# A change to a kernel

A Trainium2 kernel in Tile. Each change is traced through the code before it is run; then its result is given, and at the end why.

## The inputs

From the reference program:

~~~python
D_MODEL = 1024
BATCH = 1
SEQ = 256
DEPTH = 2
GRID_W = 64
CTX_LEN = 256
HEAD_DIM = 64
ROPE_BASE = 10000.0
EPS = 1e-6
NA_HEADS = 8
NA_WIN_ROWS = 8
NA_WIN_COLS = 16
NA_QCOLS = 16
NA_KCOLS = 32
NA_WIDTH = NA_HEADS * HEAD_DIM
SSM_HEADS = 16
SSM_HEADDIM = 64
SSM_D_INNER = SSM_HEADS * SSM_HEADDIM
SSM_STATE = 128
SSM_GROUPS = 2
SSM_CONV = 5
SSM_CONV_CH = SSM_D_INNER + 2 * SSM_GROUPS * SSM_STATE
SCAN_CHUNK = 128
SWA_HEADS = 8
SWA_KV_HEADS = 2
SWA_WINDOW = 128
SWA_BLOCK = 128
SWA_Q = SWA_HEADS * HEAD_DIM
SWA_KV = SWA_KV_HEADS * HEAD_DIM
RET_HEADS = 8
RET_QK_DIM = 64
RET_V_DIM = 128
RET_QK = RET_HEADS * RET_QK_DIM
RET_V = RET_HEADS * RET_V_DIM
EVEN_IN = 3 * NA_WIDTH + SSM_D_INNER + SSM_CONV_CH + 2 * SSM_HEADS
EVEN_OUT = NA_WIDTH + SSM_D_INNER
ODD_IN = SWA_Q + 2 * SWA_KV + 2 * RET_QK + 2 * RET_V
ODD_OUT = SWA_Q + RET_V
D_FF = 2816
N_EXPERTS = 8
TOP_K = 2
D_FF_EXPERT = 3584
kernel_name = "hybrid_diffusion_prefix_backbone"
~~~

The reference program's inputs, by name, type and shape:

~~~text
x: float32 [1, 256, 1024]
c: float32 [1, 1024]
ctx: float32 [1, 256, 1024]
c_ctx: float32 [1024]
ada_w: float32 [2, 1024, 6144]
ada_b: float32 [2, 6144]
norm_attn_g: float32 [2, 1024]
norm_ffn_g: float32 [2, 1024]
ev_w_in: float32 [1, 1024, 4128]
ev_w_out: float32 [1, 1536, 1024]
na_rpb: float32 [1, 8, 15, 31]
ssm_conv_w: float32 [1, 5, 1, 1536]
ssm_conv_b: float32 [1, 1536]
ssm_dt_bias: float32 [1, 2, 16]
ssm_a_log: float32 [1, 2, 16]
ssm_d: float32 [1, 16]
ssm_norm_g: float32 [1, 1024]
ffn_w1: float32 [1, 1024, 2816]
ffn_w3: float32 [1, 1024, 2816]
ffn_w2: float32 [1, 2816, 1024]
od_w_in: float32 [1, 1024, 3840]
od_w_out: float32 [1, 1536, 1024]
swa_sink: float32 [1, 8]
ret_log_decay: float32 [1, 2, 8]
ret_gn_g: float32 [1, 1024]
ret_gn_b: float32 [1, 1024]
moe_router: float32 [1, 1024, 8]
moe_w1: float32 [1, 8, 1024, 3584]
moe_w3: float32 [1, 8, 1024, 3584]
moe_w2: float32 [1, 8, 3584, 1024]
final_g: float32 [1024]
~~~

## The kernel

This version passes the check below. Parts that the changes do not touch are left out, as marked.

~~~python
import math
from contextlib import ExitStack
import numpy as np
import concourse.bass as bass
import concourse.tile as tile
from concourse import mybir
from concourse._compat import with_exitstack
F32 = mybir.dt.float32
F32R = mybir.dt.float32r
I32 = mybir.dt.int32
AF = mybir.ActivationFunctionType
ALU = mybir.AluOpType
AX = mybir.AxisListType
PSUM = bass.MemoryType.PSUM
P = 128
# ... lines 16 to 22 left out
def _const_tables():
# ... lines 24 to 37 left out
    groups = {
        "ca": [("ident", p == r), ("ones", np.ones((P, P))), ("ult", p < r)],
        "ct": [("tle", p <= r), ("tge", p >= r), ("ugt", p > r)],
# ... lines 41 to 79 left out
    A["xt"] = xt.reshape(KD, P, 512).transpose(1, 0, 2)
    cc = np.zeros((P, KD, 32), np.float32)
    cc[:, :, 0] = _cols(c_ctx)
    cc[:, :, 1] = _cols(c[0])
    cc[:, 0, 16] = 1.0
    A["cc"] = cc
    aw = ada_w.reshape(2, KD, P, 3, 2, 2, 512)
    A["ada"] = aw[0].transpose(2, 0, 4, 1, 3, 5).reshape(3, KD, 2, P, 1024)[:2]
    A["ad4"] = aw[0, :, :, 2, 0].reshape(KD, P, 1024)
    ac = aw.reshape(2, 4, 2, P, 3, 2, 2, 512).transpose(0, 4, 6, 5, 1, 3, 2, 7).reshape(2, 3, 4, 4, P, 1024)
    A["adc"] = cat([ac[0, 2, 1::2], ac[1].reshape(12, 4, P, 1024)])
    vec = [_cols(ada_b[0]), _cols(ada_b[1]),
           _cols(norm_attn_g[0]), _cols(norm_attn_g[1]), _cols(norm_ffn_g[0]), _cols(norm_ffn_g[1]),
           _cols(final_g), _cols(ssm_norm_g[0]),
           _cols(ret_gn_g[0]), _cols(ret_gn_b[0]), _cols(ssm_conv_b[0]),
           ssm_conv_w[0, :, 0, :].reshape(5, 12, P).transpose(2, 1, 0).reshape(P, 60),
           _cols(cat([ssm_dt_bias[0].reshape(-1), np.zeros(96, np.float32)]))]
    ld = ret_log_decay[0]
    vec += [np.repeat(ld.reshape(2, 4, 2).transpose(2, 0, 1), 64, axis=0).reshape(P, 8)]
    A["vec"] = cat(vec, axis=1)
    rows = [ssm_a_log[0].reshape(-1), ssm_d[0], swa_sink[0], ld.reshape(-1)]
    A["row"] = cat(rows)[None, :]
    w = ev_w_in[0]
    q, k, v, z, xbc, dt = np.split(w, np.cumsum([512, 512, 512, 1024, 1536])[:].tolist(), axis=1)
    dtp = cat([dt, np.zeros((D, 96), np.float32)], axis=1)
    bx = _blocks(cat([q, k, dtp, xbc, z], axis=1))
    bx[:48] = bx[:48].reshape(3, 2, 2, 4, P, P).transpose(2, 0, 1, 3, 4, 5).reshape(48, P, P)
    A["evx"] = _tiles(bx)
    A["evv"] = v.reshape(4, 2, P, 512).transpose(0, 2, 1, 3).reshape(4, P, 1024)
    for i in range(3):
        A["evo%d" % i] = _tiles(_blocks(ev_w_out[0, 512 * i:512 * i + 512]))
    f = cat([ffn_w1[0].reshape(D, NF, 1, P), ffn_w3[0].reshape(D, NF, 1, P)], axis=2).reshape(D, 2 * NF * P)
    A["f13"] = _tiles(_blocks(f))
    A["f2"] = _tiles(_blocks(ffn_w2[0]))
    w = od_w_in[0]
    q, k, v, rq, rk, rv, rg = np.split(w, np.cumsum([512, 128, 128, 512, 512, 1024])[:].tolist(), axis=1)
    q = q.reshape(D, 2, 4, 64).transpose(0, 2, 1, 3).reshape(D, 512)
    A["odx"] = _tiles(_blocks(cat([k, rk[:, :2 * P], q, v, rk[:, 2 * P:], rq, rg], axis=1)))
    ov = rv.reshape(2, 4, P, 4, 256).transpose(3, 0, 2, 1, 4).reshape(8, P, 1024)
    A["odv"] = ov
    wo = od_w_out[0]
    wq = wo[:512].reshape(2, 4, 64, D).transpose(1, 0, 2, 3).reshape(512, D)
    A["ods"] = _tiles(_blocks(wq))
    A["odr"] = _tiles(_blocks(wo[512:]))
    q0 = np.arange(256)
    kc = np.arange(64)
    qr, qc = q0 // 64, q0 % 64
    c0 = np.clip(qc - 8, 0, 48)
    ok = (kc[None, :] >= c0[:, None]) & (kc[None, :] < c0[:, None] + 16)
    ci = np.clip(kc[None, :] - qc[:, None] + 15, 0, 30)
    dr = np.arange(4)[None, :] - qr[:, None] + 7
    b = na_rpb[0][:, dr[:, :, None], ci[:, None, :]]
    b = np.where(ok[None, :, None, :], b, np.float32(NEG))
    A["nab"] = b.reshape(8, 2, P, 256).transpose(0, 2, 1, 3).reshape(8, P, 512)
    A["rt"] = moe_router[0].reshape(KD, P, NE).transpose(1, 0, 2)
    m13 = cat([moe_w1[0].reshape(NE, 1, 2, 4, P, 7, 512), moe_w3[0].reshape(NE, 1, 2, 4, P, 7, 512)], axis=1)
    A["m13"] = m13.transpose(0, 5, 1, 2, 4, 3, 6).reshape(NE, 7, 4, P, 2048)
    m2 = moe_w2[0].reshape(NE, 7, 2, 2, P, 1024)
    A["m2"] = m2.transpose(0, 1, 2, 4, 3, 5).reshape(NE, 7, 2, P, 2048)
    return {k: np.ascontiguousarray(v, dtype=np.float32) for k, v in A.items()}
VOFF = {}
_o = 0
for _n, _w in (("adab0", 48), ("adab1", 48), ("ga0", 8), ("ga1", 8), ("gf0", 8), ("gf1", 8), ("fin", 8),
               ("sng", 8), ("rgg", 8), ("rgb", 8), ("cvb", 12), ("cvw", 60), ("dtb", 1), ("ldp", 8)):
    VOFF[_n] = (_o, _w)
    _o += _w
@with_exitstack
def tile_backbone(ctx: ExitStack, tc: tile.TileContext, A, out, upto=99, dbg=None):
    nc = tc.nc
    V, S, T, G = nc.vector, nc.scalar, nc.tensor, nc.gpsimd
    NPG, NHP, NW, NA = 22, 4, 3, 2
    GN0 = 5
# ... lines 152 to 158 stand in the diff
    FT = (0,) + (2, 1, 1) * 6 + (3, 3, 3)
    NSPC = 4
    PRO = (1, 3, 5, 7)
    ONG = ((0, 0), (0, 1))
    cp = ctx.enter_context(tc.tile_pool(name="cp", bufs=1))
    c1_guard = tc.tile_pool(name="c1", bufs=1)
    c1 = c1_guard.__enter__()
    ps_guard = tc.tile_pool(name="ps", bufs=1, space=PSUM)
    ps = [ps_guard.__enter__()]
    dr = ctx.enter_context(tc.tile_pool(name="dr", bufs=1, space=bass.MemoryType.DRAM))
    wp_guard = tc.tile_pool(name="wp", bufs=1)
    wp = wp_guard.__enter__()
    NB = {"mm": 2, "ax": 2, "pt": 2, "po": 1, "ada": 1}
    turn = []
    def bank(tag="mm"):
        if turn and tag == "ax":
            turn.append(turn.pop(0))
            tag = turn[0]
        return ps[0].tile([P, 512], F32, tag=tag, name="bk_" + tag, bufs=NB[tag])
    ca = cp.tile([P, A["ca"].shape[1]], F32, name="ca")
    vec = cp.tile([P, A["vec"].shape[1]], F32, name="vec")
    ct = c1.tile([P, A["ct"].shape[1]], F32, tag="ct", name="ct")
    row = c1.tile([P, A["row"].shape[1]], F32, name="row")
    scc = c1.tile([P, KD, 32], F32, tag="scc", name="scc")
    xT = cp.tile([P, KD, 512], F32, name="xT")
    mhalf = cp.tile([P, 16], F32, name="mhalf")
    rtw = cp.tile([P, KD, NE], F32, name="rtw")
    shr = cp.tile([P, NE], F32, name="shr")
    rst1 = cp.tile([P, 2], F32, name="rst1")
    rtp = cp.tile([P, 64], F32, name="rtp")
    logits = cp.tile([P, 16], F32, name="logits")
    G.memset(mhalf, -0.5)
    nc.sync.dma_start(scc, A["cc"])
    for i in range(2):
        nc.sync.dma_start(xT[:, 4 * i:4 * i + 4, :], A["xt"][:, 4 * i:4 * i + 4, :])
    nc.sync.dma_start(ca, A["ca"])
    nc.sync.dma_start(vec, A["vec"])
    held = {"ca": ca, "ct": ct}
    def C(n):
        g, o, w = _CW[n]
        return held[g][:, o:o + w]
    def vc(n):
        o, w = VOFF[n]
        return vec[:, o:o + w]
    ident, ones = C("ident"), C("ones")
    def dump(name, ap):
        if dbg is not None and name in dbg:
            nc.gpsimd.dma_start(dbg[name], ap)
    pool, pages = [None], [None]
    def hp(shape, name, dt=F32):
        return pool[0].tile(shape, dt, tag="hp", name=name, bufs=NHP)
    def pm_(shape):
        return pool[0].tile(shape, F32, tag="Pm", name="Pm", bufs=2)
    def sm_(shape, name):
        t = pool[0].tile([P, 32], F32, tag="sm", name=name, bufs=8)
        n = int(np.prod(shape))
        v = t[:, :n]
        if len(shape) == 2:
            v = v.rearrange("p (a b) -> p a b", a=shape[0])
        return v
    def pg(shape, name, dt=F32, tag="pg"):
        if tag == "pg":
            return pages[0].tile(shape, dt, tag=tag, name=name, bufs=NPG)
        return pool[0].tile(shape, dt, tag=tag, name=name, bufs={"pz": 8, "nab": 2}[tag])
    class Act:
        def __init__(self, n, name, dt=F32, nz=0):
            n = (n + 1) // 2
            self.pg = [pg([P, 2, 512], name, dt, "pz" if i >= n - nz else "pg") for i in range(n)]
        def __call__(self, k, a=0, b=512):
            return self.pg[k // 2][:, k % 2, a:b]
    def araw_tile(tag="araw"):
        return wp.tile([P, 1024], F32, tag=tag, name="araw", bufs=NA if tag == "araw" else NW)
    def split(hi, lo, src):
        a = S.activation(hi, src, AF.Copy)
        v = V.tensor_tensor(lo, src, hi.bitcast(F32), op=ALU.subtract)
# ... lines 234 to 254 left out
    def mm3(o, wh, wl, xh, xl, first, last):
        T.matmul(o, wh, xh, start=first, stop=False)
        T.matmul(o, wh, xl, start=False, stop=False)
        T.matmul(o, wl, xh, start=False, stop=last)
# ... lines 259 to 261 left out
    def ada_load(l, g, k, half, tag="araw"):
        raw = pg([P, 1024], "araw", F32, tag) if tag[0] == "p" else araw_tile(tag)
# ... lines 264 to 271 left out
    def ada_evac(pa, l, g, halves):
        n = 64 * len(halves)
        sb = hp([P, 512], "adas") if l and g else pool[0].tile([P, 512], F32, tag="nab", name="adas", bufs=2)
# ... lines 275 to 314 left out
    def ada_evac2(pa, l, parts):
        n = 32 * len(parts)
        sb = hp([P, 512], "adas")
# ... lines 318 to 395 left out
    def rstd(pst, n, scale, r=None):
        r = sm_([n], "rstd") if r is None else r
        V.tensor_scalar(r, pst, scale, EPS, op0=ALU.mult, op1=ALU.add)
        G.tensor_tensor(r, r, mhalf[:, :n], op=ALU.pow)
        return r
    def diag(r, n, dg=None):
        dg = hp([P, 4, P], "dg") if dg is None else dg
        V.tensor_tensor(dg[:, :n, :], ident[:, None, :].to_broadcast([P, n, P]),
                        r[:, :, None].to_broadcast([P, n, P]), op=ALU.mult)
        return dg[:, :n, :]
    def diag_bcast(o, r, n):
        T.matmul(o, ones, diag(r, n), start=True, stop=True)
    sqs = {}
    def norm_sq(s, k, fresh=True, hold=False):
# ... lines 410 to 413 left out
        else:
            sq = hp([P, 256], "sq")
# ... lines 416 to 430 left out
    def norm_apply(l, w, s, k, pb, hf):
        sh = 0 if w == 0 else 3
        r = slice(s * 256, s * 256 + 256)
        t = hp([P, 256], "nt")
        V.tensor_tensor(t, xT[:, k, r], pb, op=ALU.mult)
        if k % 2:
            S.activation(hf, t, AF.Identity, scale=gs[:, l, w, s, k:k + 1], bias=mcol(l, s, sh, k))
        else:
            V.tensor_scalar(hf, t, gs[:, l, w, s, k:k + 1], mcol(l, s, sh, k), op0=ALU.mult, op1=ALU.add)
    def norm_k(l, w, s, k, pb, hH, hL):
        hf = hp([P, 256], "nh")
# ... lines 442 to 453 left out
    def proj_mm(ws, m, K, xh, xl, pp, a, b, k0=0, k1=None, n=None):
        k1 = K if k1 is None else k1
        for k in range(k0, k1):
            wh, wl = ws.block(m * K + k)
            mm3(pp[:, a:b], wh, wl, xh(k, a, b), xl(k, a, b), k == 0, k == K - 1)
    def layer0():
# ... lines 460 to 464 left out
        for s in range(2):
            pbs.append(bp[:, s * 256:s * 256 + 256])
# ... lines 467 to 471 left out
        def evac_q(m, pp):
            if m < 4:
                S.activation(qH(m), pp, AF.Copy, scale=0.125)
                V.scalar_tensor_tensor(qL(m), pp, 0.125, qH(m).bitcast(F32), op0=ALU.mult, op1=ALU.subtract)
# ... lines 476 to 485 left out
        xn = [pg([P, 2, 512], "xn") for _ in range(4)]
        raws = [[ada_load(0, 0, k, 0, "pg") for k in range(KD)], []]
        ws.block(0)
        for k in range(KD):
            raws[1].append(ada_load(0, 0, k, 1, "pz"))
# ... lines 491 to 494 left out
        def first_norm(half):
# ... lines 496 to 502 left out
            for k in range(4 * half, 4 * half + 4):
                hf = pool[0].tile([P, 512], F32, tag="nab", name="hf", bufs=2)
                for s in range(2):
                    r = slice(s * 256, s * 256 + 256)
                    sc, sh = gs[:, 0, 0, s, k:k + 1], mcol(0, s, 0, k)
                    if s:
                        S.activation(hf[:, r], xn[k // 2][:, k % 2, r], AF.Identity, scale=sc, bias=sh)
# ... lines 510 to 550 left out
        def scores(os, t, q0, k0, k1):
            q, k = (q0, q0 + P), (k0, k1)
            for i, (a, b) in enumerate(((qH, kH), (qH, kL), (qL, kH))):
                for hh, o in enumerate(os):
                    rr = slice(hh * 64, hh * 64 + 64)
                    T.matmul(o, a(t, *q)[rr], b(t, *k)[rr], start=i == 0, stop=i == 2)
        def nattn():
            for t in range(4):
                po = bank("po")
                ptcs = []
                bias = [pool[0].tile([P, 2, 256], F32, tag="nab", name="nab", bufs=2) for _ in range(2)]
                for hh in range(2):
                    nc.sync.dma_start(bias[hh], A["nab"][2 * t + hh].rearrange("p (q k) -> p q k", q=2))
                for qt in range(2):
                    scs = [bank("ax") for _ in range(2)]
                    scores(scs, t, 256 + qt * P, 0, 512)
                    for hh, sc in enumerate(scs):
                        V.tensor_tensor(sc[:, 256:], sc[:, 256:], bias[hh][:, qt, :], op=ALU.add)
                        sm = sm_([4], "sm")
                        V.tensor_reduce(sm[:, 0:1], sc, axis=AX.X, op=ALU.max, negate=True)
                        Pm = pm_([P, 512])
                        S.activation(Pm, sc, AF.Exp, bias=sm[:, 0:1], accum_out=sm[:, 1:2])
                        V.reciprocal(sm[:, 2:3], sm[:, 1:2])
                        V.tensor_scalar(Pm, Pm, sm[:, 2:3], None, op0=ALU.mult)
                        pt = bank("pt")
                        for kt in range(4):
                            T.transpose(pt[:, kt * P:(kt + 1) * P], Pm[:, kt * P:(kt + 1) * P], ident)
                        S.copy(pts[hh][:, :, qt * P:(qt + 1) * P], pt.rearrange("p (t k) -> p t k", t=4))
                    yield
                scs = [bank("ax") for _ in range(2)]
                for qt in range(2):
                    scores([sc[:, qt * 256:qt * 256 + 256] for sc in scs], t, qt * P, 0, 256)
                for sc in scs:
                    sm = sm_([3, 2], "smc")
                    V.tensor_reduce(sm[:, 0, :], sc.rearrange("p (q k) -> p q k", q=2), axis=AX.X, op=ALU.max,
                                    negate=True)
                    Pm = pm_([P, 2, 256])
                    for qt in range(2):
                        S.activation(Pm[:, qt, :], sc[:, qt * 256:qt * 256 + 256], AF.Exp, bias=sm[:, 0, qt:qt + 1],
                                     accum_out=sm[:, 1, qt:qt + 1])
                    V.reciprocal(sm[:, 2, :], sm[:, 1, :])
                    V.tensor_tensor(Pm, Pm, sm[:, 2, :, None].to_broadcast([P, 2, 256]), op=ALU.mult)
                    pt = bank("pt")
                    for qt in range(2):
                        for kt in range(2):
                            T.transpose(pt[:, (kt * 2 + qt) * P:(kt * 2 + qt + 1) * P],
                                        Pm[:, qt, kt * P:(kt + 1) * P], ident)
                    PTc = hp([P, 2, 256], "PTc")
                    S.copy(PTc, pt.rearrange("p (k q) -> p k q", k=2))
                    ptcs.append(PTc)
                for c0, n, src in ((256, 4, pts), (0, 2, ptcs)):
                    for kt in range(n):
                        for i in range(2):
                            T.matmul(po[i * 64:i * 64 + 64, c0:c0 + 256],
                                     vt[:, kt, (2 * t + i) * 64:(2 * t + i) * 64 + 64], src[i][:, kt, :],
                                     start=kt == 0, stop=kt == n - 1)
                yield
                split(nH(t), nL(t), po)
        na_it = nattn()
        pp = proj(8)
        dtT = hp([P, 512], "dtT")
        S.activation(dtT, pp, AF.Identity, bias=vc("dtb"))
        pt = bank("pt")
        for c in range(4):
            T.transpose(pt[:, c * P:(c + 1) * P], dtT[:, c * P:(c + 1) * P], ident)
        dtp = pg([P, 8, 4, 32], "dtp")
        x, u, w1, ln, rc, dt, av, wd = [dtp[:, i] for i in range(8)]
        na = c1.tile([P, 32], F32, name="na")
        V.tensor_copy(x, pt.rearrange("p (c k) -> p c k", c=4)[:, :, 0:32])
        S.activation(u, x, AF.Abs)
        S.activation(u, u, AF.Exp, scale=-1.0)
        S.activation(na, row[:, 0:32], AF.Exp)
        V.tensor_scalar(w1, u, 1.0, None, op0=ALU.add)
        S.activation(ln, w1, AF.Ln)
        V.reciprocal(rc, w1)
        V.tensor_scalar(w1, w1, 1.0, None, op0=ALU.subtract)
        V.tensor_tensor(u, u, w1, op=ALU.subtract)
        V.tensor_tensor(u, u, rc, op=ALU.mult)
        V.tensor_tensor(ln, ln, u, op=ALU.add)
        V.scalar_tensor_tensor(dt, x, 0.0, ln, op0=ALU.max, op1=ALU.add)
        V.scalar_tensor_tensor(av, dt, -1.0, na[:, None, :].to_broadcast([P, 4, 32]), op0=ALU.mult, op1=ALU.mult)
        pst = bank("ax")
        psv = pst[:, :384].rearrange("p (c k) -> p c k", c=4)
        for o, w, a, b in ((0, "tle", 0, 16), (16, "tge", 16, 32), (32, "ugt", 0, 16), (48, "ult", 16, 32),
                           (64, "ones", 0, 32)):
            T.matmul(psv[:, :, o:o + b - a], C(w), av[:, :, a:b], start=True, stop=True)
        ex = c1.tile([P, 4, 96], F32, name="ex")
        S.activation(ex, psv, AF.Exp)
# ... lines 639 to 647 stand in the diff
                T.matmul(pac[32 * i:32 * i + 32, c * P:(c + 1) * P], av[:, c, :], C("tge" if i % 2 else "tle"),
                         start=True, stop=True, tile_position=(0, 32 * i))
        acs = pg([P, 2, 512], "acs")[0:64, 0]
        S.activation(acs, pac[0:64, :], AF.Copy)
        acd = dr.tile([64, 512], F32, name="acd")
        nc.sync.dma_start(acd, acs)
        cacc = Act(12, "cacc")
        cvw, cvb = vc("cvw"), vc("cvb")
        for i, m in enumerate((8, 9, 10, 11, 0, 1, 2, 3, 4, 5, 6, 7)):
            pp = proj(9 + m)
            xp = pp.rearrange("p (s t) -> p s t", s=2)
            acc = cacc(m).rearrange("p (s t) -> p s t", s=2)
            S.activation(acc, xp, AF.Copy, scale=cvw[:, m * 5 + 2:m * 5 + 3])
            for d in (-2, -1, 1, 2):
                a0, a1, b0 = max(0, -d), 256 - max(0, d), max(0, d)
                V.scalar_tensor_tensor(acc[:, :, a0:a1], xp[:, :, b0:b0 + a1 - a0],
                                       cvw[:, m * 5 + d + 2:m * 5 + d + 3], acc[:, :, a0:a1],
                                       op0=ALU.mult, op1=ALU.add)
            if i >= 1:
                next(na_it, None)
        for _ in na_it:
            pass
        for i in range(2):
            nc.sync.dma_start(xT[:, 4 * i:4 * i + 4, :], A["xt"][:, 4 * i:4 * i + 4, :])
        xtok = [pg([P, 1024], "xtok") for _ in range(4)]
        BT = pg([P, 2, 512], "BT")
        CT = pg([P, 2, 512], "CT")
        Btok = pg([P, 4, 2, P], "Btok")
        z = Act(8, "z", F32, 4)
        def hb(ap):
            return ap[:, :, None].to_broadcast([P, ap.shape[1], 64])
        def hv(ap):
            return ap.rearrange("p (h d) -> p h d", d=64)
        def conv_tail(m):
            if m >= 10:
                S.activation(CT[:, m - 10, :], cacc(m), AF.Silu, bias=cvb[:, m:m + 1])
                return
            dst = BT[:, m - 8, :] if m >= 8 else cacc(m)
            S.activation(dst, cacc(m), AF.Silu, bias=cvb[:, m:m + 1])
            pt = bank("pt")
            for c in range(4):
                T.transpose(pt[:, c * P:(c + 1) * P], dst[:, c * P:(c + 1) * P], ident)
            for c in range(4):
                d2 = Btok[:, c, m - 8, :] if m >= 8 else xtok[c][:, m * P:(m + 1) * P]
                if c % 2:
                    S.activation(d2, pt[:, c * P:(c + 1) * P], AF.Copy)
                else:
                    V.tensor_copy(d2, pt[:, c * P:(c + 1) * P])
        def state(c, d, Hprev):
            H = pg([P, 1024], "H")
            if Hprev is not None:
                V.tensor_tensor(hv(H), hv(Hprev), hb(ex[:, c, 64 + d * 16:64 + d * 16 + 16]), op=ALU.mult)
            for g in range(2):
                r = slice(g * 512, g * 512 + 512)
                wx = hp([P, 512], "wx")
                o = d * 16 + g * 8
                V.tensor_tensor(hv(wx), hv(xtok[c][:, r]), hb(wd[:, c, o:o + 8]), op=ALU.mult)
                pt = bank("ax")
                T.matmul(pt, Btok[:, c, g, :], wx, start=True, stop=True)
                if Hprev is None:
                    S.copy(H[:, r], pt)
                else:
                    V.tensor_tensor(H[:, r], H[:, r], pt, op=ALU.add)
            return H
        yo = []
        def yoff(c, d, H):
            for g in range(2):
                r = slice(g * 512, g * 512 + 512)
                pt = bank("ax")
                T.matmul(pt, CT[:, g, c * P:(c + 1) * P], H[:, r], start=True, stop=True)
                tmp = hp([P, 512], "yt")
                V.tensor_tensor(hv(tmp), hv(pt), hb(ex[:, c, d * 16 + g * 8:d * 16 + g * 8 + 8]), op=ALU.mult)
                V.tensor_tensor(yo[c][:, r], yo[c][:, r], tmp, op=ALU.add)
        def ssm1():
            for m in (8, 9, 10, 11, 0, 1, 2, 3, 4, 5, 6, 7):
                conv_tail(m)
                if m % 2:
                    yield
            for c in range(4):
                yo.append(pg([P, 1024], "yo"))
                G.tensor_tensor(hv(yo[c]), hv(xtok[c]), hb(row[:, 32:48]), op=ALU.mult)
            for d, seq in ((1, (1, 0, 3, 2)), (0, (0, 1, 2, 3))):
                H = None
                for n in range(3):
                    H = state(seq[n], d, H)
                    yoff(seq[n + 1], d, H)
                    yield
        ya = []
        psq, bks = [], []
        def gsum(g, parts):
            bks.append(bank("po"))
            for t in range(4):
                for i, sq in enumerate(parts):
                    T.matmul(bks[g][:, t:t + 1], sq[:, t * P:(t + 1) * P], ones[:, 0:1],
                             start=i == 0, stop=i == len(parts) - 1)
        def gdiag(g):
            return diag(rstd(bks[g][:, 0:4], 4, 1.0 / 512), 4)
        def gnorm(g, dg):
            yH, yL = Act(4, "yH", F32R), Act(4, "yL", F32R)
            ya.append((yH, yL))
            pb = bank("ax")
            T.matmul(pb, ones, dg, start=True, stop=True)
            for i in range(4):
                m = g * 4 + i
# ... lines 752 to 767 stand in the diff
                if n < 16:
# ... lines 769 to 807 stand in the diff
                V.tensor_tensor(z(pr), z(pr), py, op=ALU.mult)
                if pr == 4:
                    gsum(0, psq)
                    psq.clear()
                sq = pm_([P, 512])
                S.activation(sq, z(pr), AF.Square)
                if psq and pr < 7:
                    G.tensor_tensor(psq[0], psq[0], sq, op=ALU.add)
                else:
                    psq.append(sq)
                yield
                if pr == 4:
                    dg = gdiag(0)
                if pr == GN0:
                    gnorm(0, dg)
            gsum(1, psq)
            gnorm(1, gdiag(1))
        s1 = ssm1()
        for m in range(8):
            pp = proj(21 + m)
            S.activation(z(m), pp, AF.Silu)
            next(s1, None)
            next(s1, None)
        for _ in s1:
            pass
        dump("xtok0", xtok[0])
        need(0, 1)
        def out_proj(i, wo, m):
            pp = bank()
            proj_mm(wo, m, 4, *(ya[0] if i else (nH, nL)), pp, 0, 512)
            for _ in range(TKO):
                tick()
            for s in range(2):
                resid(0, 2, m, pp[:, s * 256:s * 256 + 256], s)
        todo = [(i, wo, m) for i in range(2) for wo in [Stream(A["evo%d" % i])] for m in range(8)]
        for i, _ in enumerate(ssm2()):
            for _ in range(TKS if i < 8 else 0):
                tick()
            if todo[0][0] == 0 or ya:
                out_proj(*todo.pop(0))
        dump("ys", z.pg[0])
        for t in todo:
            out_proj(*t)
        wo = Stream(A["evo2"])
        for m in range(2):
            pp = bank()
            proj_mm(wo, m, 4, *ya[1], pp, 0, 512)
            for s in range(2):
                resid(0, 2, m, pp[:, s * 256:s * 256 + 256], s, True)
        need(0, 2)
        fH, fL = Act(8, "fH", F32R), Act(8, "fL", F32R)
        for s in range(2):
            for m in range(2, 8):
                pp = bank()
                proj_mm(wo, m, 4, *ya[1], pp, s * 256, s * 256 + 256)
                resid(0, 2, m, pp[:, s * 256:s * 256 + 256], s, True)
            norm(0, 1, s, fH, fL)
        dump("x1", xT)
        return fH, fL
    def ffn0(hH, hL):
        ws = Stream(A["f13"])
        gH, gL = Act(NF, "gH", F32R, 4), Act(NF, "gL", F32R, 4)
        pre = [bank(), bank(), bank("ax")]
        for s in range(2):
            for i in range(3):
                proj_mm(ws, i, 8, hH, hL, pre[i], s * 256, s * 256 + 256)
        for f in range(NF):
            if f:
                with tc.issue_after(gate[1]):
                    for _ in range(FT[f]):
                        next(bg1, None)
            pp = []
            for i in range(2):
                if pre:
                    pp.append(pre.pop(0))
                    continue
                pp.append(bank())
                proj_mm(ws, 2 * f + i, 8, hH, hL, pp[i], 0, 512)
            sl = hp([P, 512], "fsl")
# ... lines 887 to 908 left out
    def layer1(hH, hL):
        nc.sync.dma_start(rtw, A["rt"])
        for g in ("cA", "cB", "cC"):
            held[g] = pg([P, A[g].shape[1]], g)
            nc.sync.dma_start(held[g], A[g])
        cos, sin = C("cos"), C("sin")
        ws = Stream(A["odx"])
        def rope(dst, src):
            pt = bank("ax")
            T.matmul(pt[:, 0:256], C("perm"), src, start=True, stop=True)
            t1 = hp([P, 2, 256], "rp")
            G.tensor_tensor(t1[:, 0], src, cos, op=ALU.mult)
            V.tensor_tensor(t1[:, 1], pt[:, 0:256], sin, op=ALU.mult)
            V.tensor_tensor(dst, t1[:, 0], t1[:, 1], op=ALU.add)
        lt = pg([P, 8, 64], "lt", F32, "nab")
        def lgam(dst, src, n):
            e, w1, ln, rc = [lt[:, i, :n] for i in range(4)]
            S.activation(e, src, AF.Exp)
            V.tensor_scalar(w1, e, -1.0, 1.0, op0=ALU.mult, op1=ALU.add)
            S.activation(ln, w1, AF.Ln)
            V.reciprocal(rc, w1)
            V.scalar_tensor_tensor(w1, w1, 1.0, e, op0=ALU.subtract, op1=ALU.add)
            V.tensor_tensor(w1, w1, rc, op=ALU.mult)
            V.tensor_tensor(dst, ln, w1, op=ALU.subtract)
# ... lines 933 to 937 left out
        for d in range(2):
            for jt in range(2):
                S.activation(jd[:, d, jt, :], lg[:, d * 8:d * 8 + 8], AF.Exp,
                             scale=C("jb" if d else "jf")[:, jt:jt + 1])
        kT = pm_([P, 512])
        kHL = pg([P, 2, 512], "k1s", F32R)
        kH, kL = kHL[:, 0], kHL[:, 1]
        rkT = Act(4, "rk")
        rqT = pg([P, 4, 256], "rq")
        qH, qL = pg([P, 4, 256], "q1H", F32R, "pz"), pg([P, 4, 256], "q1L", F32R, "pz")
        def evac_rk(m, pp):
            S.activation(rkT(m), pp, AF.Copy, scale=0.125)
# ... lines 950 to 963 left out
        for m in range(4):
            pp = proj(3 + m, 256)
            q = hp([P, 2, 256], "qtmp")
            S.activation(q[:, 0], pp[:, 256:], AF.Copy, scale=0.125)
            rope(q[:, 1], q[:, 0])
            split(qH[:, m, :], qL[:, m, :], q[:, 1])
        v1 = pg([P, 4, P], "v1", F32, "nab")
        rv = [pg([P, 1024], "rv") for _ in range(4)]
        vT = hp([P, 512], "vT")
# ... lines 973 to 977 left out
        def vproj(n):
            pv = [bank() for _ in range(2)]
            for k in range(KD):
# ... lines 981 to 983 left out
                for t in range(4):
                    r = (t * P, (t + 1) * P)
                    o = pv[t // 2][:, t % 2 * 256:t % 2 * 256 + 256]
                    for i, (x, y) in enumerate(((hH, wh), (hH, wl), (hL, wh))):
                        T.matmul(o, x(k, *r), y[:, cs], start=k == 0 and i == 0 and t % 2 == 0,
                                 stop=k == 7 and i == 2, skip_group_check=True)
            for t in range(4):
                S.activation(rv[t][:, n * 256:n * 256 + 256], pv[t // 2][:, t % 2 * 256:t % 2 * 256 + 256], AF.Copy)
        sH, sL = pg([P, 4, 256], "sH", F32R, "pz"), pg([P, 4, 256], "sL", F32R, "pz")
        def swa():
            for t in range(4):
                po = bank("po")
                PTs = [pg([P, 4, 256], "PT", F32, "pz") for _ in range(2)]
                for qt in range(2):
# ... lines 998 to 1004 left out
                    for kv, sc in enumerate(scs):
                        h = t + 4 * kv
                        V.tensor_tensor(sc[:, mr], sc[:, mr], C("m%d" % qt), op=ALU.add)
# ... lines 1008 to 1012 left out
                        S.activation(Pm, sc, AF.Exp, bias=sm[:, 0:1], accum_out=sm[:, 1:2])
                        S.activation(sm[:, 2:3], snk, AF.Exp, bias=sm[:, 0:1])
# ... lines 1015 to 1028 left out
        dec = [pg([P, 2, 2, 256], "dec") for _ in range(4)]
        def decay(h):
            e = dec[h // 2][:, h % 2]
            ef = e.rearrange("p a b -> p (a b)")
            V.tensor_scalar(ef, C("rf"), lg[:, h:h + 1], None, op0=ALU.mult)
            V.scalar_tensor_tensor(ef, C("rb"), lg[:, 8 + h:9 + h], ef, op0=ALU.mult, op1=ALU.add)
            S.activation(ef, ef, AF.Exp)
# ... lines 1036 to 1049 left out
        for m in range(4):
            step(ST[m + 6])
            pp = proj(10 + m, 256)
            rq = hp([P, 256], "rqt")
# ... lines 1054 to 1060 left out
        for d in range(2):
            qd = pg([P, 4, 256], "qd")
            for t in range(4):
                e = hp([P, 256], "qe")
                S.activation(e, C("im" if d else "ip1"), AF.Exp, scale=lgp[:, d * 4 + t:d * 4 + t + 1])
                G.tensor_tensor(qd[:, t, :], rqT[:, t, :], e, op=ALU.mult)
            Q.append(qd)
        kt_ = pg([P, 2, 512], "ktok")
# ... lines 1069 to 1073 left out
        Hr = pg([P, 2, 512], "hr")
        for d in range(2):
            kd = pg([P, 2, 512], "kd")
            for jt in range(2):
                V.tensor_tensor(kd[:, jt, :].rearrange("p (h e) -> p h e", e=64),
                                kt_[:, jt, :].rearrange("p (h e) -> p h e", e=64),
                                jd[:, d, jt, :, None].to_broadcast([P, 8, 64]), op=ALU.mult)
            ph = bank("ax")
            for h in range(8):
                o = ph[(h % 2) * 64:(h % 2) * 64 + 64, (h // 2) * P:(h // 2 + 1) * P]
                for jt in range(2):
                    T.matmul(o, kd[:, jt, h * 64:(h + 1) * 64], rv[jt][:, h * P:(h + 1) * P],
                             start=jt == 0 and h < 2, stop=jt == 1, skip_group_check=True)
            S.copy(Hr[:, d, :], ph)
        yc = [pg([P, 4, 256], "yc", F32, "pz") for _ in range(2)]
        rgs = [wp.tile([P, 4, 256], F32, tag="araw", name="rgs", bufs=NA) for _ in range(2)]
        yH = [pg([P, 4, 256], "yH1", F32R, "pz") for _ in range(2)]
        yL = [pg([P, 4, 256], "yL1", F32R, "pz") for _ in range(2)]
        def ret():
            pst = bank("ada")
            for t in range(4):
# ... lines 1095 to 1112 left out
                for (h, rr), o in zip(heads, bk):
# ... lines 1114 to 1117 left out
                    sq = hp([P, 256], "sqv")
                    S.activation(sq, yv, AF.Square)
                    for q in range(2):
                        T.matmul(pst[:, h * 2 + q:h * 2 + q + 1], sq[:, q * P:(q + 1) * P], ones[:, 0:1],
                                 start=h == 0 and q == 0, stop=True, skip_group_check=True)
                yield
                h = 2 * t + 1
                if h % 4 == 3:
                    g = h // 4
                    r = rstd(pst[:, g * 8:g * 8 + 8], 8, 1.0 / P)
                    for q in range(2):
                        pb = bank("ax")
                        diag_bcast(pb, r[:, q * 4:q * 4 + 4], 4)
                        for i in range(2):
                            hh = g * 4 + q * 2 + i
                            yv = yc[g][:, hh % 4, :]
                            V.scalar_tensor_tensor(yv, yv, vc("rgg")[:, hh:hh + 1], pb[:, i * 256:i * 256 + 256],
                                                   op0=ALU.mult, op1=ALU.mult)
                            V.scalar_tensor_tensor(yv, yv, vc("rgb")[:, hh:hh + 1], rgs[g][:, hh % 4, :],
                                                   op0=ALU.add, op1=ALU.mult)
                            split(yH[g][:, hh % 4, :], yL[g][:, hh % 4, :], yv)
# ... lines 1139 to 1147 left out
        wpool.append(wguard[0].__enter__())
# ... lines 1149 to 1164 left out
        for k in range(KD):
            T.matmul(psh, mcol(1, 1, 3, k).to_broadcast([P, P]), rtw[:, k, :], start=k == 0, stop=k == 7)
# ... lines 1167 to 1174 left out
        def xg_mm(m, xg):
            if m % 2 == 0:
                ptx.append(bank("pt"))
            for t in range(2):
                T.matmul(pl[:, t * 8:t * 8 + 8], xg[:, t * P:(t + 1) * P], rtw[:, m, :], start=m == 0 and t == 0,
                         stop=m == 7, skip_group_check=True)
# ... lines 1181 to 1186 left out
        for m in range(8):
# ... lines 1188 to 1193 left out
            if m in SPL:
                ready.append(split2(*loaded.pop(0), SPC))
# ... lines 1196 to 1198 left out
            xg = hp([P, 256], "xg")
            S.activation(xg, xT[:, m, 256:], AF.Copy, scale=gs[:, 1, 1, 1, m:m + 1])
# ... lines 1201 to 1213 left out
    def dense(o, shs, xh, xl):
        wh, wl = next_w()
        for k in range(4):
            cs = slice(k * 512, k * 512 + 512)
            for t in range(2):
                ts = slice(t * P, t * P + P)
                T.matmul(o[t], xh[:, k, ts], wh[:, cs], start=k == 0, stop=False)
                T.matmul(o[t], xh[:, k, ts], wl[:, cs], start=False, stop=False)
# ... lines 1222 to 1224 left out
    def route():
        rt = hp([P, 256], "rt")
        G.memset(rt[:, 0:112], 0.0)
        rank8 = C("rank8")
        def sv(ap):
            return ap.rearrange("p (t e) -> p t e", t=2)
        def bc(ap):
            return ap[:, :, None].to_broadcast([P, 2, 8])
# ... lines 1233 to 1235 left out
        L, r8 = sv(logits), rank8[:, None, :].to_broadcast([P, 2, 8])
# ... lines 1237 to 1243 left out
        with tc.high_priority():
            top(L, mx[0], mx[1], oh1)
            V.scalar_tensor_tensor(L2, oh1, -3.0e38, L, op0=ALU.mult, op1=ALU.add)
# ... lines 1247 to 1251 left out
            T.matmul(pc[:, 0:24], C("ult"), rt[:, 0:24], start=True, stop=False)
            T.matmul(pc[:, 0:24], ones, rt[:, 32:56], start=False, stop=True)
            V.scalar_tensor_tensor(rtp[:, 32:48], pc[:, 0:16], 1.0, rt[:, 0:16], op0=ALU.add, op1=ALU.mult)
            V.tensor_scalar(rtp[:, 32:48], rtp[:, 32:48], 1.0, None, op0=ALU.subtract)
            for t in range(2):
                V.tensor_scalar(oh0[:, t, 0, :], C("iota"), slot[:, t, 0:1], None, op0=ALU.is_equal)
        V.tensor_copy(rtp[:, 48:56], pc[:, 16:24])
        V.tensor_tensor(rtp[:, 56:58], mx[2], mx[0], op=ALU.subtract)
# ... lines 1260 to 1281 left out
    def fetch():
        loaded.append(plan.pop(0)())
    def prime():
# ... lines 1285 to 1288 left out
        ready.append(split2(*loaded.pop(0), SPC if lead[0] < NSPC else 2048))
# ... lines 1290 to 1302 left out
    for p in (0, 2, 3, 4, 5, 6, 7):
        for c in range(7):
            jobs.append((p, c))
            if p >= 4:
                if job in (1, 5, 9, 13, 17, 20, 23):
                    jobs.append((1, sum(j[0] == 1 for j in jobs)))
# ... lines 1309 to 1314 left out
    for n in range(len(jobs) + 1):
        if n < len(jobs):
            for i in range(4):
                plan.append(lambda p=jobs[n][0], c=jobs[n][1], i=i: load2(w_get(p)[0](c, i), p >= 4))
        if n:
            for q in range(2):
                plan.append(lambda p=jobs[n - 1][0], c=jobs[n - 1][1], q=q, n=n: load2(w_get(p)[1](c, q), p >= 4,
                                                                                 2 if n == len(jobs) else 1))
    def moe(mp, dw, oh0):
        iota, iotd, rank8 = C("iota"), C("iotd"), C("rank8")
# ... lines 1325 to 1330 left out
        def bc(ap):
            return ap[:, :, None].to_broadcast([P, 2, 8])
# ... lines 1333 to 1336 left out
        idx.append(idxi)
# ... lines 1338 to 1340 left out
        hp([P, 256], "nt")
# ... lines 1342 to 1353 left out
        for hf in range(2):
            for t in range(2):
                src = xT[:, 4 * t + 2 * hf:4 * t + 2 * hf + 2, 0:256]
                hi, lo = [hTok[:, i, t, hf * 512:hf * 512 + 512].rearrange("p (a b) -> p a b", a=2) for i in range(2)]
                S.activation(hi, src, AF.Copy, scale=rst1[:, t:t + 1])
                if (hf, t) in ONG:
                    tmp = mp.tile([P, 2, 256], F32, tag="g", name="tmp", bufs=3)
                    G.tensor_scalar(tmp, src, rst1[:, t:t + 1], None, op0=ALU.mult)
                    G.tensor_tensor(lo, tmp, hi.bitcast(F32), op=ALU.subtract)
                else:
                    tok = V.scalar_tensor_tensor(lo, src, rst1[:, t:t + 1], hi.bitcast(F32), op0=ALU.mult, op1=ALU.subtract)
# ... lines 1365 to 1369 left out
        def gather_out(o, blocks, ks):
            ev = []
            for i, k in enumerate(ks):
                sh = mcol(1, 1, 3, k)
                for j, b in enumerate(blocks):
                    w, c = P if len(b) == 2 else 64, (i * len(blocks) + j) * P
                    src, hi = o[:, c:c + w], b[0][:, k, 0:w]
                    a = S.activation(hi, src, AF.Identity, bias=sh)
                    if b[0].dtype != F32:
                        ev.append((b[1][:, k, :] if len(b) == 2 else b[0][:, k, 64:128], src, sh, hi))
            for lo, src, sh, hi in ev:
                v = V.scalar_tensor_tensor(lo, src, sh, hi.bitcast(F32), op0=ALU.add, op1=ALU.subtract)
# ... lines 1382 to 1415 left out
        def stage_a0():
# ... lines 1417 to 1421 left out
            with tc.issue_after(after[0]):
                for t in range(2):
                    S.activation(gd[t], dw[t], AF.Copy, scale=rst1[:, t:t + 1])
# ... lines 1425 to 1439 left out
        with tc.issue_after(after[0]):
            S.activation(mx[0], mx[0], AF.Exp)
        V.tensor_scalar(mx[1], mx[0], 1.0, None, op0=ALU.add)
        V.reciprocal(mx[1], mx[1])
        V.tensor_tensor(mx[0], mx[0], mx[1], op=ALU.mult)
        V.tensor_tensor(oh1, oh1, bc(mx[1]), op=ALU.mult)
        V.tensor_tensor(oh2, oh2, bc(mx[0]), op=ALU.mult)
        V.tensor_tensor(gate, oh1, oh2, op=ALU.add)
        pm3, pr3, pq3 = [pmt[:, i].rearrange("p (a b) -> p a b", a=8) for i in range(3)]
        def rows(ap):
            return ap[:, None, :].to_broadcast([P, 8, 8])
        def colb(ap):
            return ap[:, :, None].to_broadcast([P, 8, 8])
        key, rank, idxf = sm[:, 1, 0:8], sm[:, 1, 8:16], sm[:, 2, 0:8]
        with tc.issue_after(after[1]):
            V.tensor_tensor(key, cnt, C("big0"), op=ALU.add)
        V.tensor_tensor(pm3, rows(key), colb(key), op=ALU.is_gt)
        V.tensor_tensor(pr3, rows(key), colb(key), op=ALU.is_equal)
        V.tensor_tensor(pr3, pr3, C("lt8").rearrange("p (a b) -> p a b", a=8), op=ALU.mult)
        V.tensor_tensor(pr3, pr3, pm3, op=ALU.add)
        V.tensor_reduce(rank, pr3, axis=AX.X, op=ALU.add)
        V.tensor_tensor(pm3, colb(iota8), rows(rank), op=ALU.is_equal)
# ... lines 1462 to 1494 left out
        def prep(specs, blocks, later):
            oh = mk_oh(specs)
            ohT = mk_ohT(oh, specs)
            for k in range(KD):
                if later:
                    fills.append(lambda k=k: gather_k(oh, blocks, k))
# ... lines 1501 to 1503 left out
        def stage_a(blocks, mid=None):
# ... lines 1505 to 1519 left out
            for b, blk in enumerate(blocks):
# ... lines 1521 to 1532 left out
                gl.append((g, 0 if whole else len(blk)))
            return gl
        def stage_t0(gd, g3):
# ... lines 1536 to 1544 left out
            for i in range(4):
                S.activation(gf[:, i * P:(i + 1) * P], p1[:, i * P:(i + 1) * P], AF.Silu, bias=sb4[:, i:i + 1])
# ... lines 1547 to 1550 left out
        def stage_t(gl):
# ... lines 1552 to 1554 left out
            for g, kind in gl:
# ... lines 1556 to 1559 left out
                if kind == 0:
                    gf = mp.tile([P, 4, 64], F32, tag="gh", name="gf", bufs=2)
                    V.tensor_copy(gf, pt[:, 0:256].rearrange("p (a b) -> p a b", a=4))
                    gT.append([gf])
                    continue
                gh = mp.tile([P, 4, P], F32R, tag="gh", name="gh", bufs=2)
                if kind == 2:
                    gl_ = mp.tile([P, 4, P], F32R, tag="gl", name="gl", bufs=2)
                    split(gh.rearrange("p a b -> p (a b)"), gl_.rearrange("p a b -> p (a b)"), pt)
                    gT.append([gh, gl_])
                else:
                    split(gh[:, :, 0:64], gh[:, :, 64:128], pt[:, 0:256].rearrange("p (a b) -> p a b", a=4))
                    gT.append([gh])
# ... lines 1573 to 1595 left out
        def closing(k):
            if k == 0:
                end["ss"] = bank("po")
            if not k and "x" not in end:
                end["sq"], end["x"] = [mp.tile([P, KD, 256], F32, tag="xg", name=n, bufs=4) for n in ("sq", "xf")]
                end["dg"] = hp([P, 4, P], "dg")
# ... lines 1602 to 1609 left out
            with tc.issue_after(a.ins):
                for i in range(KD):
# ... lines 1612 to 1614 left out
                    else:
                        S.activation(o, x, AF.Copy, scale=g)
        def finish(src, gi, ohT, last=False):
            for half in range(2):
# ... lines 1619 to 1621 left out
                S.activation(yhv, src[half], AF.Copy, scale=gsl[:, gi:gi + 1])
                V.scalar_tensor_tensor(ylv, src[half], gsl[:, gi:gi + 1], yhv.bitcast(F32),
                                       op0=ALU.mult, op1=ALU.subtract)
# ... lines 1625 to 1635 left out
                for m in range(2):
                    fills.append(lambda m=m, comb=comb: comb(m))
# ... lines 1638 to 1672 left out
        for p, c in jobs:
# ... lines 1674 to 1682 left out
            def mid():
                if prev is not None:
                    gT.append(stage_t(prev[1]))
# ... lines 1686 to 1693 left out
        V.tensor_copy(base, C("caps"))
        V.tensor_tensor(ov, cntp, base, op=ALU.is_gt)
# ... lines 1696 to 1702 left out
        with tc.For_i(0, nov, 1):
# ... lines 1704 to 1726 left out
            for c in range(7):
                for src in [w13(c, i) for i in range(4)] + [w2(c, q) for q in range(2)]:
                    plan.append(lambda src=src: load2(src, False))
# ... lines 1730 to 1738 left out
        for k in range(0, KD, 2):
            xk = xf[:, k:k + 2, :]
            V.tensor_tensor(xk, xk, pb[:, None, :].to_broadcast([P, 2, 256]), op=ALU.mult)
            nc.sync.dma_start(out[:, k:k + 2, :], xk)
    wguard = [None]
    with tc.tile_pool(name="pgp", bufs=1) as pgp:
        pool[0] = pgp
        pages.append(tc.tile_pool(name="pgr", bufs=1, side="right"))
# ... lines 1747 to 1754 left out
    if upto >= 4:
        with tc.tile_pool(name="mp", bufs=1, reuse_waits="tile") as mp:
# ... lines 1757 to 1776 left out
~~~

## The check

Each version is built for the chip and then run in the instruction-level simulator with its race detector on. The run must end, and the outputs must be finite and agree with the reference within bounds. A version can fail by a data race, a semaphore race, a deadlock, NaN or inf, wrong values, a read of memory that it has not written, or a refusal by the build. The simulator fills memory that was never written with NaN and refuses most reads of bytes that still belong to an earlier tile. Tile gives a tile its slot at its first write; tiles of one tag take their slots in the order in which the code first writes them, while other ready work may be reordered; a deadlock over slots is found when the kernel is built.

## Change 1, to the kernel above

~~~diff
--- before.py
+++ after.py
@@ -152,7 +152,6 @@
     WPRE = (3, 7)
     TKP, TKO, TKS = range(6, 29, 3), 0, 1
     ST = (1, 1, 1, 1, 1, 1, 1, 1, 0, 0)
-    ONACT = ((0, 0), (0, 1), (1, 1))
     AHEAD, LEAD, NWT, PRE, SPL = 1, 4, 11, (1, 3, 5, 7), (1, 3)
     LEADS = (6, 6, 6, 6, 5)
     SPC, ODP = 512, 2
@@ -639,9 +638,9 @@
         V.tensor_tensor(wd, ex[:, :, 32:64], dt, op=ALU.mult)
         V.tensor_scalar(rc, dt, 1e-37, None, op0=ALU.max)
         S.activation(ln, rc, AF.Ln)
-        lndt, lnda, acj = ln, x, w1
-        V.tensor_copy(acj, psv[:, :, 0:32])
-        V.tensor_tensor(lnda, lndt, psv[:, :, 0:32], op=ALU.subtract)
+        lnda, acj = x, w1.rearrange("p a b -> p (a b)").rearrange("p (o c) -> p o c", c=4)
+        V.tensor_copy(acj.rearrange("p o c -> p c o"), psv[:, :, 0:32])
+        V.tensor_tensor(lnda, ln, psv[:, :, 0:32], op=ALU.subtract)
         pac = bank("ax")
         for i in range(2):
             for c in range(4):
@@ -752,16 +751,16 @@
                 V.scalar_tensor_tensor(z(m), z(m), vc("sng")[:, m:m + 1], pb, op0=ALU.mult, op1=ALU.mult)
                 split(yH(i), yL(i), z(m))
         def ssm2():
-            cbf = pg([P, 4, 2, P], "cbf")
-            cbb = pg([P, 4, 2, P], "cbb")
+            cbf = pg([P, 2, 4, P], "cbf")
+            cbb = pg([P, 2, 4, P], "cbb")
             for g in range(2):
                 pt = bank("ax")
                 for c in range(4):
                     r = slice(c * P, (c + 1) * P)
                     T.matmul(pt[:, r], BT[:, g, r], CT[:, g, r], start=True, stop=True)
                 ptv = pt.rearrange("p (c k) -> p c k", c=4)
-                V.tensor_tensor(cbf[:, :, g, :], ptv, C("tle")[:, None, :].to_broadcast([P, 4, P]), op=ALU.mult)
-                V.tensor_tensor(cbb[:, :, g, :], ptv, C("tge")[:, None, :].to_broadcast([P, 4, P]), op=ALU.mult)
+                V.tensor_tensor(cbf[:, g], ptv, C("tle")[:, None, :].to_broadcast([P, 4, P]), op=ALU.mult)
+                V.tensor_tensor(cbb[:, g], ptv, C("tge")[:, None, :].to_broadcast([P, 4, P]), op=ALU.mult)
             yield
             Eb = [pg([P, 2, 4, P], "E") for _ in range(5)]
             def bcast(n):
@@ -769,39 +768,35 @@
                     sel = n % 2 * 48 + n // 2 * 2
                     nc.sync.dma_start(Eb[n % 5].rearrange("p a b c -> p (a b c)"),
                                       acd[sel:sel + 2].rearrange("a b -> (a b)").partition_broadcast(P))
+            def clamp(n):
+                o = n % 2 * 16 + n // 2 * 2
+                e = Eb[n % 5].rearrange("p a b c -> p (a b) c")
+                V.tensor_tensor(e, e, acj[:, o:o + 2, :].rearrange("p a b -> p (a b)")[
+                    :, :, None].to_broadcast([P, 8, P]), op=ALU.min)
             for n in range(3):
                 bcast(n)
+            clamp(0)
             for pr in range(8):
                 g = pr // 4
                 py = bank("pt")
                 for d in range(2):
-                    Es = []
                     E2 = Eb[(2 * pr + d) % len(Eb)]
                     bcast(2 * pr + d + 3)
+                    if 2 * pr + d + 1 < 16:
+                        clamp(2 * pr + d + 1)
                     for hh in range(2):
                         o = d * 16 + 2 * pr + hh
                         E = E2[:, hh]
-                        onact = (d, hh) in ONACT
                         for c in range(4):
-                            if onact:
-                                S.activation(E[:, c, :], E[:, c, :], AF.Relu, scale=-1.0,
-                                             bias=acj[:, c, o:o + 1])
-                            else:
-                                V.tensor_scalar(E[:, c, :], E[:, c, :], lnda[:, c, o:o + 1],
-                                                lndt[:, c, o:o + 1], op0=ALU.add, op1=ALU.min)
-                        S.activation(E, E, AF.Exp, scale=-1.0 if onact else 1.0)
-                        V.tensor_tensor(E, E, (cbb if d else cbf)[:, :, g, :], op=ALU.mult)
-                        xh = [xtok[c][:, (2 * pr + hh) * 64:(2 * pr + hh + 1) * 64] for c in range(4)]
-                        if onact:
-                            xd = hp([P, 4, 64], "xd")
-                            for c in range(4):
-                                G.tensor_scalar(xd[:, c, :], xh[c], dt[:, c, o:o + 1], None, op0=ALU.mult)
-                            xh = [xd[:, c, :] for c in range(4)]
-                        Es.append((xh, E))
+                            S.activation(E[:, c, :], E[:, c, :], AF.Exp, bias=lnda[:, c, o:o + 1])
+                    (V if d else G).tensor_tensor(E2.rearrange("p a b c -> p a (b c)"), E2.rearrange("p a b c -> p a (b c)"),
+                                    (cbb if d else cbf)[:, g].rearrange("p b c -> p (b c)")[:, None, :].to_broadcast(
+                                        [P, 2, 512]), op=ALU.mult)
                     for c in range(4):
                         for hh in range(2):
-                            T.matmul(py[hh * 64:hh * 64 + 64, c * P:(c + 1) * P], Es[hh][0][c],
-                                     Es[hh][1][:, c, :], start=d == 0 and c == 0, stop=False, skip_group_check=True)
+                            T.matmul(py[hh * 64:hh * 64 + 64, c * P:(c + 1) * P],
+                                     xtok[c][:, (2 * pr + hh) * 64:(2 * pr + hh + 1) * 64], E2[:, hh, c, :],
+                                     start=d == 0 and c == 0, stop=False, skip_group_check=True)
                 for c in range(4):
                     T.matmul(py[:, c * P:(c + 1) * P], yo[c][:, pr * P:(pr + 1) * P], ident, start=False, stop=True,
                              skip_group_check=True)
~~~

### Trace

**Step 1. Hunks in order.**
- `ONACT` is deleted from the constants.
- `lndt` goes as a name. `acj` becomes a view of `w1`, shaped [P,32,4] instead of [P,4,32]. `lnda` stays on `x`.
- `cbf` and `cbb` (tag `pg`) change from [P,4,2,P] to [P,2,4,P], and their writes use `[:, g]`.
- A new `clamp(n)` takes the min of `Eb[n % 5]` with `acj` in place on VectorE. It is called for 0 before the loop, then for 2·pr+d+1.
- The per-head Relu or `tensor_scalar`, the whole-head Exp and the `xd` tiles (tag `hp`) go. Four Exp activations per head with bias `lnda` replace them. One multiply per `E2` runs on GpSimd for d=0 and on VectorE for d=1.
- The matmuls read `xtok` and `E2` directly.

**Step 2. The `acj` view.** `w1` is `dtp[:, 2]`, so its [P,4,32] block is 128 contiguous words. Merging `(a b)` and splitting as `(o c)` with c=4 gives 32·4 = 128, with steps 4 and 1. The write goes through `"p o c -> p c o"`, shape [P,4,32] with steps 1 and 4, against `psv[:, :, 0:32]`, also [P,4,32]. Element (c,o) lands at word 4o+c. Does the relayout overwrite a live `w1`? Its readers are the softplus lines (`S.activation(ln, w1, AF.Ln)`, the reciprocal, the subtractions), all earlier in the code, and Tile tracks them as write-after-read. One input is in PSUM and the output is fp32 in SBUF, which VectorE allows.

**Step 3. `lnda`.** It is `ln - psv`, with `ln` = Ln(max(dt,1e-37)) written two lines before. `x` was last read by the `dt` instruction. `psv` columns 0 to 31 hold the `tle` sums for heads 0 to 15 and the `tge` sums for heads 16 to 31. Of `lndt`, `lnda` and `acj`, only `lnda` and `acj` are needed later, and both have writers before `ssm2`. Of the names removed, `lndt` and `ONACT` have no reader in the printed lines. Some lines are left out and cannot be checked for either name.

**Step 4. Contents of E against the clamp index.** `bcast(n)` takes `sel = n % 2 * 48 + n // 2 * 2`.
- n=0: rows 0 and 1 of `acd`, forward `tle`, heads 0 and 1. Clamp o=0.
- n=1: rows 48 and 49. Rows 32 to 63 were made with `tge`, so these are columns 16 and 17. Clamp o=16.
- n=7: sel 54, columns 22 and 23. Clamp o = 16+6 = 22.
- n=15: sel 62, columns 30 and 31. Clamp o = 16+14 = 30, slice 30:32, inside 32.

Each row has 512 values, chunk then position, which fills [2,4,P] as (hh, c, i). `acj[:, o:o+2, :]` merges to 8 values ordered (head, chunk), and `e` merges `(a b)` the same way. Both operands are [P,8,P] and the pairing agrees.

**Step 5. Algebra.** The old branch gave exp(min(E + ln dt − a_j, ln dt)). The new one gives exp(min(E, a_j) + ln dt − a_j), with the same real value. The old Relu branch gave exp(−relu(a_j − E)) and put dt on x. The product is again the same, because dt now sits inside the exponential. Can the Exp overflow where a_i > a_j? The min caps the exponent near ln dt, so masked entries stay finite before the multiply by 0. With dt at 1e-37 the exponent is about −85, which is finite too. Does the clamped case lose precision? a_j + (ln dt − a_j) rounds at the size of a_j, an error already present in the old E + `lnda` sum for nearby pairs. ScalarE applies scale and bias as one fused step, with scale 1. No excess over the old error appears.

**Step 6. The mask multiply.** `cbf[:, g]` is [P,4,P], contiguous, written from `ptv` times `tle`. For g=0 and g=1 both halves are written before the first `yield`. The read merges to [P,512] and repeats it over two heads with step 0, giving [P,2,512] to match `E2`. Both heads of pair pr (2pr and 2pr+1) lie in group g = pr//4: pr=3 gives heads 6 and 7, g=0; pr=4 gives 8 and 9, g=1. The direction is kept: `cbb` for d=1, `cbf` for d=0. Is GpSimd legal here? All three operands are fp32 in SBUF, in `pg` tiles, with no PSUM. Each Q7 core reads only its own partitions of data that ScalarE wrote, and Tile adds that wait. Per the Trainium skill's SBUF page, GpSimd and two-input VectorE work contend for the shared port, which costs time, not correctness. Every VectorE input starts at partition 0, so the two-quadrant hang does not arise.

**Step 7. The ring of five, k = 2·pr+d.**
- Before the loop: loads 0, 1, 2, then clamp 0.
- k=0: load 3 into slot 3, clamp 1 on slot 1, use slot 0.
- k=1: load 4 into slot 4, clamp 2, use slot 1.
- k=2: load 5 into slot 0, after the matmuls of k=0. Clamp 3 in slot 3, use slot 2.
- k=7: load 10 into slot 0, last read at k=5. Clamp 8 in slot 3, use slot 2.
- k=12: load 15 into slot 0, clamp 13, use slot 2.
- k=15: no load (18 ≥ 16), no clamp (16), use slot 0.

Every index 0 to 15 is clamped exactly once, after its load and before its Exp. Could a clamp placed ahead of step k's work close a wait cycle on VectorE? Clamp k+1 needs load k+1, which needs the matmuls of k−4. Those depend only on VectorE work already issued ahead, and load 5 was itself issued three steps before its clamp is consumed. No cycle forms.

**Step 8. Slots.** `cbf`, `cbb` and the five `E` keep their byte sizes and first-write order. `Eb[3]` and `Eb[4]` are still first written by loads 3 and 4. `hp` loses the `xd` tiles, and others of that tag are wider, so the slot size does not grow. Their removal takes waits away with them and leaves no reader behind. `dtp` lives on through `lnda` and `acj`, as it did before.

**Step 9. Matmuls.** `E2[:, hh, c, :]` is [P,128] and `xtok[c]` gives 64 columns, so the output is 64×128 in `py`. The start is at d=0, c=0 for each hh, hence on separate quadrant pairs: one clear each. The later chunks find clear bits and overwrite, and d=1 accumulates. The `yo` matmul adds over all 128 partitions with start False. For d=0 the GpSimd write of the whole `E2` precedes the PE read by Tile's dependency.

**Step 10. Weighing.** No fault was found in indices, order, space or operand rules. The riskiest new access is the in-place clamp of a slot that DMA refills, paired with the relaid `acj`. It is closed by `o = n % 2 * 16 + n // 2 * 2` matching `sel`, and by the load at k+3 staying clear of k and k+1 modulo 5. What remains open is a reader in the left-out lines or an unprinted builder check. The version is expected to pass.

Verdict before the run: it passes the check (chance of passing: 90 in 100).

### Result

The version passed the check. It also gave the right result on a Trainium2 chip.

## Why change 1 passed

A near version produced NaN or inf:

~~~text
NonfiniteError: dt.float32@E_2419_set:[[1024, 128], [1, 128]]_acted has 3984 nonfinite elements, 24.31640625%
~~~

From that version to this one:

~~~diff
--- before.py
+++ after.py
@@ -639,5 +639,6 @@
         V.tensor_scalar(rc, dt, 1e-37, None, op0=ALU.max)
         S.activation(ln, rc, AF.Ln)
-        lnda = x
+        lnda, acj = x, w1.rearrange("p a b -> p (a b)").rearrange("p (o c) -> p o c", c=4)
+        V.tensor_copy(acj.rearrange("p o c -> p c o"), psv[:, :, 0:32])
         V.tensor_tensor(lnda, ln, psv[:, :, 0:32], op=ALU.subtract)
         pac = bank("ax")
@@ -768,6 +769,12 @@
                     nc.sync.dma_start(Eb[n % 5].rearrange("p a b c -> p (a b c)"),
                                       acd[sel:sel + 2].rearrange("a b -> (a b)").partition_broadcast(P))
+            def clamp(n):
+                o = n % 2 * 16 + n // 2 * 2
+                e = Eb[n % 5].rearrange("p a b c -> p (a b) c")
+                V.tensor_tensor(e, e, acj[:, o:o + 2, :].rearrange("p a b -> p (a b)")[
+                    :, :, None].to_broadcast([P, 8, P]), op=ALU.min)
             for n in range(3):
                 bcast(n)
+            clamp(0)
             for pr in range(8):
                 g = pr // 4
@@ -776,4 +783,6 @@
                     E2 = Eb[(2 * pr + d) % len(Eb)]
                     bcast(2 * pr + d + 3)
+                    if 2 * pr + d + 1 < 16:
+                        clamp(2 * pr + d + 1)
                     for hh in range(2):
                         o = d * 16 + 2 * pr + hh
@@ -781,6 +790,7 @@
                         for c in range(4):
                             S.activation(E[:, c, :], E[:, c, :], AF.Exp, bias=lnda[:, c, o:o + 1])
-                    V.scalar_tensor_tensor(E2, E2, 3.0e38, (cbb if d else cbf)[:, None, g].to_broadcast([P, 2, 4, P]),
-                                           op0=ALU.min, op1=ALU.mult)
+                    (V if d else G).tensor_tensor(E2.rearrange("p a b c -> p a (b c)"), E2.rearrange("p a b c -> p a (b c)"),
+                                    (cbb if d else cbf)[:, g].rearrange("p b c -> p (b c)")[:, None, :].to_broadcast(
+                                        [P, 2, 512]), op=ALU.mult)
                     for c in range(4):
                         for hh in range(2):
~~~

The place most likely to break is the exponential on the masked side. `acd` holds cumulative sums, and since `av` is negative they fall along a forward chunk, so for positions the mask will discard, E minus the local sum is positive and can be large. `clamp(n)` takes `op=ALU.min` of the whole slot with `acj`. The exponent min(E, a_j) + ln dt − a_j can then never exceed ln dt, apart from rounding. The view pairs each value correctly, because `o = n % 2 * 16 + n // 2 * 2` follows `sel`, and `acj` is laid out head then chunk, like the slot.

The near version had neither `acj` nor `clamp`. It ran the same Exp with `bias=lnda[:, c, o:o + 1]` on raw E and bounded the result only afterwards with `scalar_tensor_tensor(E2, E2, 3.0e38, ...)`. The message names an E tile, pattern `[[1024, 128], [1, 128]]`, suffix `_acted`: one 128×128 chunk, just written by that activation. Of its 16384 elements 3984 are nonfinite, the printed 24.31640625%. The min at 3.0e38 came one instruction too late for a check made on the activation's output. That rule comes from the message. Whether the near version's final values would have been right on a chip is not run.

The trace in hindsight. The forecast was right. Step 5 decided it: "the min caps the exponent near ln dt". Step 4 supports it by matching `sel` to the clamp index for n = 0, 1, 7 and 15, and step 7 by clamping each of the 16 loads once, before its Exp. Recounted, two remarks are false. Step 5's "No excess over the old error appears" holds only against the old `tensor_scalar` branch: the three (d, hh) pairs in `ONACT` took `acj` minus E directly, with no `lnda` in the sum, so for them the rounding at the size of a_j is new. Step 3 puts the write of `ln` two lines before `lnda`; it is three. The result settles step 3's doubt about a reader of `lndt` or `ONACT` in left-out lines, and step 10's doubt about an unprinted builder check. Step 5's precision argument was reasoning without numbers; the result shows only that the error stays within the check's bounds.

To carry over. When a masked decay is rewritten as one exponential with a bias, check that the exponent is bounded before the Exp on the entries the mask discards. A bound or mask applied after it does not stop the simulator's finite check on the activation's own output.
